# A change to a kernel

A Trainium2 kernel in raw Bass. Each change is traced through the code before it is run; then its result is given, and at the end why.

## The inputs

From the reference program:

~~~python
D_MODEL = 2048
BATCH = 1
SEQ = 256
DEPTH = 1
CONF_WIDTH = D_MODEL // 2
CONF_KERNEL = 31
SCONV_WIDTH = D_MODEL // 2
SCONV_KERNEL = 3
HEAD_DIM = 64
N_Q_HEADS = (D_MODEL // 2) // HEAD_DIM
N_KV_HEADS = 4
Q_WIDTH = N_Q_HEADS * HEAD_DIM
KV_WIDTH = N_KV_HEADS * HEAD_DIM
WINDOW = 128
BLOCK = 128
N_BRANCH = 3
D_FF = 4 * D_MODEL
RMS_EPS = 1e-6
LN_EPS = 1e-5
IN_SPLITS = (CONF_WIDTH, CONF_WIDTH,
             SCONV_WIDTH, SCONV_WIDTH, SCONV_WIDTH,
             Q_WIDTH, KV_WIDTH, KV_WIDTH,
             N_BRANCH * D_MODEL)
IN_WIDTH = sum(IN_SPLITS)
kernel_name = "hybrid_conformer_shortconv_swa_sink_block"
_drawn_inputs = setup_inputs
def setup_inputs(seed: int = 0) -> dict:
    key = jax.random.key(seed)
    ks = jax.random.split(key, 20)
    f32 = jnp.float32
    def nrm(k, shape, scale):
        return jax.random.normal(k, shape, f32) * scale
    return {
        "x": nrm(ks[0], (BATCH, SEQ, D_MODEL), 1.0),
        "norm_mix_g": 1.0 + nrm(ks[1], (DEPTH, D_MODEL), 0.02),
        "w_in": nrm(ks[2], (DEPTH, D_MODEL, IN_WIDTH), D_MODEL ** -0.5),
        "gate_b": nrm(ks[3], (DEPTH, N_BRANCH, D_MODEL), 0.02),
        "conf_dw": nrm(ks[4], (DEPTH, CONF_KERNEL, CONF_WIDTH), CONF_KERNEL ** -0.5),
        "conf_ln_g": 1.0 + nrm(ks[5], (DEPTH, CONF_WIDTH), 0.02),
        "conf_ln_b": nrm(ks[6], (DEPTH, CONF_WIDTH), 0.02),
        "w_conf_out": nrm(ks[7], (DEPTH, CONF_WIDTH, D_MODEL), CONF_WIDTH ** -0.5),
        "sconv_w": nrm(ks[8], (DEPTH, SCONV_KERNEL, SCONV_WIDTH), SCONV_KERNEL ** -0.5),
        "w_sconv_out": nrm(ks[9], (DEPTH, SCONV_WIDTH, D_MODEL), SCONV_WIDTH ** -0.5),
        "sinks": nrm(ks[10], (DEPTH, N_Q_HEADS), 0.5),
        "w_attn_out": nrm(ks[11], (DEPTH, Q_WIDTH, D_MODEL), Q_WIDTH ** -0.5),
        "w_mix_out": nrm(ks[12], (DEPTH, D_MODEL, D_MODEL), D_MODEL ** -0.5),
        "norm_ffn_g": 1.0 + nrm(ks[13], (DEPTH, D_MODEL), 0.02),
        "w_up": nrm(ks[14], (DEPTH, D_MODEL, D_FF), D_MODEL ** -0.5),
        "w_down": nrm(ks[15], (DEPTH, D_FF, D_MODEL), D_FF ** -0.5),
        "final_g": 1.0 + nrm(ks[16], (D_MODEL,), 0.02),
    }
def setup_inputs(seed=0):
    import zlib
    import numpy as np
    out = dict(_drawn_inputs(seed))
    spreads = {}
    factors = {'norm_mix_g': 2.852,
     'gate_b': 8.0,
     'conf_ln_g': 60.392,
     'conf_ln_b': 64.0,
     'sinks': 64.0,
     'norm_ffn_g': 11.644,
     'final_g': 8.469}
    for name, (base, spread) in spreads.items():
        noise = np.random.default_rng([zlib.crc32(name.encode()), seed]).standard_normal(out[name].shape)
        drawn = base * np.exp(spread * noise) if base else spread * noise
        out[name] = __import__('jax').numpy.asarray(drawn.astype(out[name].dtype))
    for name, factor in factors.items():
        out[name] = (out[name] * factor).astype(out[name].dtype)
    return out
~~~

## The kernel

This version passes the check below. Parts that the changes do not touch are left out, as marked.

~~~python
import concourse.bass as bass
from concourse import mybir
from contextlib import ExitStack
F32 = mybir.dt.float32
F32R = mybir.dt.float32r
ACT = mybir.ActivationFunctionType
ALU = mybir.AluOpType
AX = mybir.AxisListType
P = 128
D = 2048
SEQ = 256
FF = 4 * D
NT = D // P
W2 = D // 2
HT = W2 // P
TAPS = 31
# ... lines 17 to 19 left out
KVH = 4
KVW = KVH * HD
BLK = 128
SC = 3 * BLK
# ... lines 24 to 26 left out
COLS = 256
KT = 4
ROWS = KT * P
# ... lines 30 to 32 left out
DCOLS = 512
DKT = KT * COLS // DCOLS
DROWS = DKT * P
KDOWN = D // DROWS
NBLK = D // DCOLS
# ... lines 38 to 44 left out
class Phase:
    def __init__(self, name, trips, groups, slab0, group0):
        self.name, self.trips, self.slab0, self.group0 = name, trips, slab0, group0
        self.slabs = []
        for n, size in enumerate(groups):
            self.slabs += [(n, i, size) for i in range(size)]
        self.ngroups = len(groups)
        self.nslabs = len(self.slabs)
        assert self.nslabs % RING == 0
# ... lines 54 to 60 stand in the diff
        ph = phases[name] = Phase(name, trips, groups, s, g)
        s, g = s + trips * ph.nslabs, g + trips * ph.ngroups
    for name, trips, groups in (("up", 4, [KFULL] * 2), ("down", NBLK // 2, [KDOWN] * 2)):
        ph = phases[name] = Phase(name, trips, groups, s, g)
        s, g = s + trips * ph.nslabs, g + trips * ph.ngroups
    return phases
PH = plan()
TOKEN_ROWS = ("B", "C", "A", "mix", "down")
BRANCH = {"A": 0, "B": 1, "C": 2}
# ... lines 70 to 73 left out
TOTAL = PH["up"].slab0 + CHUNKS * CHUNK_SLABS
PAIR = [(0, 0), (0, 1), (1, 0), (1, 1), (0, 2), (1, 2), (0, 3), (1, 3), (0, 4), (1, 4), (0, 5), (1, 5)]
PAIR_ENDS = {False: [(0, 6), (1, 6), (0, 7), (1, 7)], True: [(0, 6), (0, 7), (1, 6), (1, 7)]}
P_BANK = {"P1": 0, "P6": 1, "P7": 2, "P5": 3}
# ... lines 78 to 101 stand in the diff
    if ph.name in ("mix", "down") and t:
        return ph, c, t - 1
    if ph.name == "up" and isinstance(t, int) and not (isinstance(c, int) and c == 0):
        return PH["down"], c - 1, PH["down"].trips - 1
    return None
CONV_SHORT = dict(enumerate([2, 2, 2, 1, 2, 2, 2, 0, 1, 1, 1, 0]))
CONV_B = dict(enumerate([1, 1, 2, 1, 0, 2, 2, 1, 1, 1, 2, 1]))
AT = {"scores": (2, 4), "top": (2, 4), "exp": ((3, 3), (6, 6)), "norm": (4, 7), "transpose": (6, 9),
# ... lines 110 to 120 stand in the diff
def walk(eng, body):
    def loop(name, c=0, first=0):
        with eng.Fori(first, PH[name].trips) as t:
            body(PH[name], c, t)
# ... lines 125 to 147 left out
def slab_of(ph, c, t, k):
    return ph.slab0 + k + t * ph.nslabs + c * CHUNK_SLABS
# ... lines 150 to 153 left out
def build(nc, x, norm_mix_g, w_in, gate_b, conf_dw, conf_ln_g, conf_ln_b, w_conf_out, sconv_w,
# ... lines 155 to 158 left out
    with ctx:
        def sb(name, shape, dt=F32):
            return ctx.enter_context(nc.sbuf_tensor(name, shape, dt))
        def sem(name):
            return ctx.enter_context(nc.semaphore(name))
# ... lines 164 to 167 left out
        h_hl = sb("h_hl", [P, NT, 2, SEQ], F32R)
# ... lines 169 to 171 left out
        GLU_AT = HT * 2 * SEQ
        CONV_AT = GLU_AT + HT * (PADL + SEQ)
        REGION = CONV_AT + HT * SEQ
        region = sb("region", [P, REGION])
        def view(name, whole, offset, shape, dt=F32):
            return nc.alloc_sbuf_tensor_at(name, shape, dt, offset=nc.lookup_mloc(whole).addr + 4 * offset)
# ... lines 178 to 180 left out
        m_hl = view("m_hl", region, 0, [P, NT, 2, SEQ], F32R)
# ... lines 182 to 190 left out
        w_forms = view("w_forms", merged, 0, [P, 2, 4, DCOLS], F32R)
        a_forms = view("a_forms", z_ba, 0, [P, 4, 2, 4, P], F32R)
        merged_tok = view("merged_tok", merged, 0, [P, 2, D])
        square = view("square", z_ba, D, [P, DCOLS])
        q_t = sb("q_t", [P, HT, SEQ])
        w_sums = view("w_sums", q_t, 0, [P, 4, DCOLS])
        k_dup = sb("k_dup", [P, KVH, SEQ])
        v_tok = sb("v_tok", [P, 2, KVW])
        pair = [sb(f"pair{i}", [P, 2, SEQ]) for i in range(3)]
        wide_gate = sb("wide_gate", [P, 2, DCOLS])
        second = view("second", wide_gate, 0, [P, 2, SEQ])
        gate = view("gate", wide_gate, DCOLS, [P, 2, SEQ])
        p_part = view("p_part", wide_gate, DCOLS, [P, DCOLS])
        gated = sb("gated", [P, 2, (TAPS3 - 1) + SEQ])
        bias_row = view("bias_row", gated, 0, [P, DCOLS])
        product = view("product", pair[0], 0, [P, DCOLS])
        probs = sb("probs", [P, 2, 2, SC])
        probs_t = sb("probs_t", [P, 2, SC])
        q_now = sb("q_now", [P, 2, SEQ])
        k_now = sb("k_now", [P, 1, SEQ])
# ... lines 211 to 216 stand in the diff
        rstd = sb("rstd", [P, SEQ])
        stat = sb("stat", [P, SEQ])
# ... lines 219 to 228 left out
        mix_stat = sb("mix_stat", [P, 4, 2])
        acc = ctx.enter_context(nc.psum_tensor("acc", [P, 8, 512], F32))
        aux = [acc[:, 4 + i, :] for i in range(4)]
        raw_full = [sem(f"raw_full{i}") for i in range(RING)]
        hi_done, lo_done, slab_used = sem("hi_done"), sem("lo_done"), sem("slab_used")
        half_copied, half_sum, evac_done = sem("half_copied"), sem("half_sum"), sem("evac_done")
# ... lines 235 to 240 left out
        glu_sig, glu_done, gated_done, short_step, z_b_f, z_b_hi, z_b_lo = (sem(n) for n in (
            "glu_sig", "glu_done", "gated_done", "short_step", "z_b_f", "z_b_hi", "z_b_lo"))
        conv_a, conv_b, conv_c = sem("conv_a"), sem("conv_b"), sem("conv_c")
        k_in, v_t, v_copied = sem("k_in"), sem("v_t"), sem("v_copied")
        q_ready, v_ready, s_ready, masked, top_step, exp_done, norm_step, t_ready, t_copied, o_ready, o_step = (
            sem(n) for n in ("q_ready", "v_ready", "s_ready", "masked", "top_step", "exp_done", "norm_step",
                             "t_ready", "t_copied", "o_ready", "o_step"))
# ... lines 248 to 253 stand in the diff
        hid_f, hid_hi, hid_lo = sem("hid_f"), sem("hid_hi"), sem("hid_lo")
        f_one, f_raw, f_hi, f_lo = sem("f_one"), sem("f_raw"), sem("f_hi"), sem("f_lo")
        t_raw, t_two, t_hi, t_lo = sem("t_raw"), sem("t_two"), sem("t_hi"), sem("t_lo")
        c_full, p_one, p_sum, p_last = sem("c_full"), sem("p_one"), sem("p_sum"), sem("p_last")
        gf_in, y_sq, y_gain = sem("gf_in"), sem("y_sq"), sem("y_gain")
        y_add = sem("y_add")
        sum3, var3, root3, rstd3, stored = (sem(n) for n in ("sum3", "var3", "root3", "rstd3", "stored"))
        half_ready = sem("half_ready")
        scaled = [sem(f"scaled{i}") for i in range(4)]
# ... lines 263 to 265 left out
        def both512(row):
            return row[:, None, :].to_broadcast((P, 2, DCOLS))
        def wide_rows(slab):
            return slab.rearrange("p (k b) n -> p k (b n)", k=DKT)
# ... lines 270 to 282 stand in the diff
            return (16 * (ph.slab0 // RING + k // RING + 1) + t * (16 * ph.nslabs // RING)
                    + c * (16 * CHUNK_SLABS // RING))
        @block.sync
        def _(sp):
            def load_x(i):
                cols = slice(*X_PARTS[i])
                sp.dma_start(y_tok[:, :, cols], x[0][:, cols].rearrange("(b p) n -> p b n", p=P)).then_inc(x_in[i], 16)
            def load_slab(ph, c, t, k):
                n, i, _ = order_of(ph, c, t)[k]
# ... lines 292 to 299 stand in the diff
                    row = i * DROWS
                else:
# ... lines 302 to 305 left out
                    step = DCOLS * 2 if ph.name in ("mix", "down") else COLS * (1 if ph.name in ("glu", "short") else 2)
                    col = t * step + starts[n]
                    row = i * (DROWS if ph.name in ("mix", "down") else ROWS)
                    if ph.name == "up":
                        col = c * D + col
                    if ph.name == "down":
                        row = c * D + row
# ... lines 313 to 321 left out
            def trip(ph, c, t):
                if ph == "v tokens":
                    return
                for k in range(ph.nslabs):
# ... lines 326 to 330 left out
                    if ph.name == "q" and k == 2 and t == 0:
                        sp.wait_ge(evac_done, PH["kv"].group0 + 1)
                        for half in range(2):
                            for odd in range(2):
# ... lines 335 to 348 stand in the diff
                rows(rows_a[:, :], norm_ffn_g[0].rearrange("(t p) -> t p", p=P), rows_in)
                rows(rows_b[0:8, :], conf_ln_g[0].rearrange("(t p) -> t p", p=P), rows_in)
                rows(rows_b[8:16, :], conf_ln_b[0].rearrange("(t p) -> t p", p=P), rows_in)
                rows(rows_b[16:40, :], sconv_w[0].rearrange("k (t p) -> (k t) p", p=P), rows_in)
# ... lines 353 to 359 left out
            for i in range(4):
                b, cols = i // 2, slice((i % 2) * W2, (i % 2 + 1) * W2)
# ... lines 362 to 379 left out
        def _(act):
            def hi(ph, c, t, k):
# ... lines 382 to 386 left out
                if not (isinstance(s, int) and s == 0):
                    act.wait_ge(slab_used, s)
                q = ahead % RING
                if ahead - 1 in quads(ph, c, t):
                    act.activation(half_rows(w_hi[:, q], 1), half_rows(w_raw[:, q], 1), ACT.Copy).then_inc(hi_done, 1)
                else:
                    act.activation(w_hi[:, q], w_raw[:, q], ACT.Copy).then_inc(hi_done, 1)
# ... lines 394 to 407 stand in the diff
                act.activation(y_square[:, :], y_tok[:, b, j * DCOLS:(j + 1) * DCOLS], ACT.Square,
                               accum_out=part_sq[:, 1, b, j:j + 1]).then_inc(y_sq, 1)
# ... lines 410 to 422 left out
            def x_squares(m):
                b, cols = m % 2, slice(m // 2 * W2, (m // 2 + 1) * W2)
# ... lines 425 to 470 left out
            def ln_hi(i):
                act.wait_ge(ln_v, 25 + 4 * i)
                act.activation(z_ba[:, 4 * i:4 * i + 4, 0, :], conv[:, 4 * i:4 * i + 4, :], ACT.Copy).then_inc(ln_act, 1)
            LN = {30: (ln_square, 0), 31: (ln_square, 1), 36: (ln_root,), 39: (ln_sigmoid, 0), 41: (ln_sigmoid, 1),
                  43: (ln_hi, 0), 44: (ln_hi, 1)}
            def merged_hi(j):
                for m in range(4):
                    tile = 4 * j + m
# ... lines 479 to 493 stand in the diff
                    tile = 4 * j + m
                    if m % 2 == 0:
                        act.wait_ge(r_t, 2 * j + m // 2 + 1)
                    act.activation(h_hl[:, tile, 0, :], mix_t(tile), ACT.Copy,
                                   scale=par[:, PR_G2 + tile:PR_G2 + tile + 1]).then_inc(r_hi, 1)
            def trip(ph, c, t):
# ... lines 500 to 505 stand in the diff
                        first_product(ph, c, t, k)
# ... lines 507 to 509 left out
                    if ph.name == "B":
                        if k == 0:
                            act.wait_ge(evac_done, PH["q"].group0 + 4)
# ... lines 513 to 528 left out
                    if ends and ph.name not in TOKEN_ROWS:
                        act.wait_ge(slab_used, slab_of(ph, c, t, k) + 1)
                        if not (isinstance(g, int) and g == 0):
                            act.wait_ge(half_sum, g)
                        b = bank(ph, n)
                        act.activation(second[:, :, :], acc[:, b:b + 2, SEQ:], ACT.Copy).then_inc(half_copied, 1)
                    if ph.name == "glu":
                        if ends and n == 1:
                            act.wait_ge(evac_done, g + 1)
                            act.activation(gate[:, :, :], pair[1][:, :, :], ACT.Sigmoid).then_inc(glu_sig, 1)
# ... lines 539 to 561 stand in the diff
                        for b in range(2):
                            if j or b:
# ... lines 564 to 566 left out
                    if ph.name == "up":
                        if isinstance(c, int) and c == 0 and isinstance(t, int) and t == 0 and k == 1:
                            mix_hi(NBLK - 1)
                            act.wait_ge(var2, 1)
                            act.activation(mix_stat[:, 2, :], mix_stat[:, 1, :], ACT.Sqrt).then_inc(root2, 1)
                        if ends:
                            j = t * 2 + n
# ... lines 574 to 580 stand in the diff
                        if k in (3, 4):
                            act.wait_ge(p_sum, P_SUMS * pair_of(ph, c, t))
# ... lines 583 to 591 left out
        def _(dve):
# ... lines 593 to 612 left out
            def forms_second(ph, c, t, k):
# ... lines 614 to 619 left out
                dve.tensor_tensor(w_sums[:, T4, :], half_rows(w_raw[:, x], 1), w_sums[:, T2, :],
                                  ALU.subtract).then_inc(t_raw, 1)
# ... lines 622 to 628 stand in the diff
                g = group_of(ph, c, t, 0)
                last = last_trip(ph, c, t)
                cols = [bass.ds(t * 2 * DCOLS + n * DCOLS, DCOLS) for n in range(2)]
                rows2 = y_tok[:, 1, bass.ds(t * 2 * DCOLS, 2 * DCOLS)].rearrange("p (n w) -> p n w", n=2)
                p6, p7, p5 = (acc[:, P_BANK[name], :] for name in ("P6", "P7", "P5"))
                read, count = (p_last, 1) if last else (half_sum, 2)
                dve.wait_ge(p_one, pair_of(ph, c, t) + 1)
                dve.wait_ge(slab_used, slab_of(ph, c, t, quads(ph, c, t)[-1] + 1) + 1)
# ... lines 637 to 650 left out
            def corner_sums(ph, c, t):
                for n in range(2):
                    cols = bass.ds(t * 2 * DCOLS + n * DCOLS, DCOLS)
# ... lines 654 to 656 left out
            def a_sums(made):
                first, second_k = (pair[1][:, e, 0:P] for e in range(2))
                third, fourth = (pair[1][:, e, P:SEQ] for e in range(2))
                form = [pair[2][:, f // 2, f % 2 * P:(f % 2 + 1) * P] for f in range(4)]
                if not (isinstance(made, int) and made == 0):
                    dve.wait_ge(f_lo, made)
                dve.tensor_tensor(form[S1], third, fourth, ALU.add).then_inc(f_one, 1)
                dve.tensor_tensor(form[S3], first, third, ALU.subtract).then_inc(f_raw, 1)
                dve.wait_ge(f_one, made * 2 + 1)
                dve.tensor_tensor(form[S2], form[S1], first, ALU.subtract).then_inc(f_one, 1)
                dve.wait_ge(f_one, made * 2 + 2)
                dve.tensor_tensor(form[S4], second_k, form[S2], ALU.subtract).then_inc(f_raw, 1)
            def a_forms_lo(made, hi_part, lo_part):
# ... lines 670 to 677 stand in the diff
                for b in range(2):
                    dve.tensor_tensor(yg_tok[:, b, cols], y_tok[:, b, cols], gf_row[:, cols], ALU.mult).then_inc(y_gain, 1)
# ... lines 680 to 810 left out
            def merged_lo(j):
                for m in range(4):
                    tile = 4 * j + m
                    dve.wait_ge(m_hi, tile + 2 - m % 2)
                    dve.tensor_tensor(m_hl[:, tile, 1, :], merged_t(tile), m_hl[:, tile, 0, :].bitcast(F32),
                                      ALU.subtract).then_inc(m_lo, 1)
# ... lines 817 to 867 left out
            def trip(ph, c, t):
# ... lines 869 to 872 left out
                for k in range(ph.nslabs):
                    if ph.name == "B":
# ... lines 875 to 877 left out
                        if k == 0:
                            dve.wait_ge(v_copied, 1)
                            dve.wait_ge(consts, 5)
                            dve.tensor_copy(v_now[:, :, :], v_tok[:, :, bass.ds(t * HD, HD)]).then_inc(v_ready, 1)
                        taps_b(t, k, 0)
                    if ph.name == "glu" and isinstance(t, int) and t == 0 and k == 4:
                        dve.wait_ge(root1, 1)
                        dve.reciprocal(mix_stat[:, 3, :], mix_stat[:, 2, :]).then_inc(inv1, 1)
                        dve.wait_ge(inv1, 1)
# ... lines 887 to 893 stand in the diff
                        token_sums(*trip_behind(ph, c, t))
                    if k + 4 in quads(ph, c, t):
# ... lines 896 to 913 left out
                    if ph.name == "glu" and isinstance(t, int) and t == 0:
# ... lines 915 to 927 left out
                        if k == 4:
                            dve.wait_ge(stat1, 1)
                            dve.tensor_copy(rstd[:, :], aux[0][:, 0:SEQ]).then_inc(rstd1, 1)
                            dve.wait_ge(rstd1, 1)
                            n, i, size = ph.slabs[3]
# ... lines 933 to 947 stand in the diff
                        continue
                    if ph.name == "up" and isinstance(c, int) and c == 0 and isinstance(t, int) and t == 0:
                        if k == 0:
                            dve.wait_ge(r_sq, 2 * NBLK)
                            dve.reduce_sum(mix_stat[:, 0, :], part_sq[:, 0, :, :], AX.X).then_inc(sum2, 1)
# ... lines 953 to 964 left out
                    if ph.name == "short":
# ... lines 966 to 968 left out
                        first = sum(CONV_SHORT[m] for m in range(k))
# ... lines 970 to 1036 left out
                    elif ph.name in BRANCH:
                        cols = bass.ds(t * DCOLS, DCOLS)
# ... lines 1039 to 1053 left out
                    elif ph.name == "up":
                        j = t * 2 + n
                        total(pair[n][:, :, :], both(rstd))
                        dve.wait_ge(evac_done, g + 1)
                        dve.scalar_tensor_tensor(pair[n][:, :, :], pair[n][:, :, :], 0.0, pair[n][:, :, :], ALU.max,
# ... lines 1059 to 1070 stand in the diff
                        j = t * 2 + n
                        cols = bass.ds(j * DCOLS, DCOLS)
                        for b, done in ((0, half_sum), (1, evac_done)):
                            dve.tensor_tensor(y_tok[:, b, cols], acc[:, bank(ph, n) + b, :], y_tok[:, b, cols],
                                              ALU.add).then_inc(done, 1)
            walk(dve, trip)
        @block.tensor
        def _(pe):
            def products(ph, c, t, k, act_hl):
# ... lines 1080 to 1085 left out
                for a in range(KT):
# ... lines 1087 to 1089 left out
                    kt = i * KT + a
                    first, final = kt == 0, kt == size * KT - 1
# ... lines 1092 to 1106 left out
            def products_as(ph, c, t, k, act_hl):
# ... lines 1108 to 1110 left out
                if i == 0:
                    pe.wait_ge(evac_done, g - 1)
                b = bank(ph, n)
                hi, lo = wide_rows(w_hi[:, q]), wide_rows(w_lo[:, q])
                order = [(a, m) for a in range(DKT) for m in range(2)]
# ... lines 1116 to 1122 stand in the diff
                    pe.matmul(acc[:, b + m, :], h_h, lo[:, a, :], start=False, stop=False)
                    last = pe.matmul(acc[:, b + m, :], h_l, hi[:, a, :], start=False, stop=final)
                last.then_inc(slab_used, 1)
            def closing_slabs(ph, c, t):
                for m in range(2):
                    for k in range(12, 16):
# ... lines 1129 to 1134 left out
                        for a in range(DKT):
                            kt = i * DKT + a
# ... lines 1137 to 1141 left out
                        if m:
                            last.then_inc(slab_used, 1)
                        elif i == size - 1:
                            last.then_inc(half_ready, 1)
            def products_quad(ph, c, t, k):
                s, i = slab_of(ph, c, t, k), order_of(ph, c, t)[k][1]
# ... lines 1148 to 1162 stand in the diff
                    return pe.matmul(acc[:, at, :], rows[1], columns[0], start=False, stop=stop)
                pe.wait_ge(lo_done, s + 1)
                product(4, whole(0, 2 * i + 1), loaded(w_x, 1), False, closing)
                pe.wait_ge(t_lo, quad * 2 + 1)
                last = product(5, whole(1, 2 * i + 1), summed(T4), False, closing)
# ... lines 1168 to 1179 stand in the diff
                product(P_BANK["P6"], form(S2), summed(T2), first, final)
                pe.wait_ge(t_lo, quad * 2 + 2)
                product(P_BANK["P7"], form(S3), summed(T3), first, final)
                product(P_BANK["P5"], form(S1), summed(T1), first, final).then_inc(slab_used, 1)
# ... lines 1184 to 1248 left out
            def trip(ph, c, t):
# ... lines 1250 to 1257 left out
                for k in range(ph.nslabs):
# ... lines 1259 to 1270 left out
                    if ph.name == "B":
                        for p in range(2):
                            if k == AT["scores"][p]:
                                scores(t, p)
                            if k == AT["transpose"][p]:
# ... lines 1276 to 1282 stand in the diff
                        elif ph.name == "C":
                            pe.wait_ge(o_step, 16)
                        else:
                            pe.wait_ge(ln_v, 31)
                    if ph.name == "C" and t * ph.nslabs + k == 28:
# ... lines 1288 to 1301 stand in the diff
                        pe.wait_ge(r_lo, KT * (i + 1))
                        if isinstance(c, int) and c == 0 and isinstance(t, int) and t == 0:
                            if k == 0:
                                pe.wait_ge(r_lo, 3 * KT)
# ... lines 1306 to 1323 left out
            def transpose_merged(j):
                pe.wait_ge(m_sum, 2 * NBLK + 2 * (j + 1))
                if j >= 2:
                    pe.wait_ge(m_lo, 4 * (j - 1))
                for m in range(4):
                    tile = 4 * j + m
                    for b in range(2):
                        last = transposed(merged_t(tile)[:, b * P:(b + 1) * P], merged_tok[:, b, tile * P:(tile + 1) * P])
                    if m % 2:
# ... lines 1333 to 1339 stand in the diff
                    pe.wait_ge(r_lo, 4 * (j - 1))
                for m in range(4):
# ... lines 1342 to 1366 left out
~~~

## The check

Each version is built for the chip and then run in the instruction-level simulator with its race detector on. The run must end, and the outputs must be finite and agree with the reference within bounds. A version can fail by a data race, a semaphore race, a deadlock, NaN or inf, wrong values, a read of memory that it has not written, or a refusal by the build. The simulator fills memory that was never written with NaN and refuses most reads of bytes that still belong to an earlier tile.

## Change 1, to the kernel above

~~~diff
--- before.py
+++ after.py
@@ -54,7 +54,7 @@
 def plan():
     rows = [("glu", 4, [KFULL] * 2), ("short", 4, [KFULL] * 3), ("kv", 1, [KFULL] * 2),
             ("q", 2, [KFULL] * 2),
-            ("B", NBLK, [KDOWN, KDOWN // 2]), ("C", NBLK, [KDOWN, KDOWN // 2]), ("A", NBLK, [KDOWN, KDOWN // 2]),
+            ("B", NBLK, [KDOWN, KDOWN // 2]), ("C", NBLK, [KDOWN, KDOWN // 2]), ("A", NBLK // 2, [KDOWN, KDOWN, KDOWN // 2, KDOWN // 2]),
             ("mix", NBLK // 2, [KDOWN] * 2)]
     phases, s, g = {}, 0, 0
     for name, trips, groups in rows:
@@ -78,24 +78,31 @@
 T1, T3, T2, T4 = range(4)
 S1, S2, S3, S4 = range(4)
 P_SUMS = 5
-MIX_QUADS = 3
+MIX_QUADS, GATE_QUADS = 3, 6
+H_FORMS, AHEAD_FORMS = 3, 6
 def last_trip(ph, c, t):
     return ph.name == "down" and isinstance(c, int) and c == CHUNKS - 1 and isinstance(t, int) and t == ph.trips - 1
 def order_of(ph, c, t):
+    if ph.name == "A":
+        return [(n, i, KDOWN) for n, i in PAIR + PAIR_ENDS[False]] + ph.slabs[16:]
     if not (ph.name == "down" or ph.name == "mix" and t == 0):
         return ph.slabs
     return [(n, i, KDOWN) for n, i in PAIR + PAIR_ENDS[last_trip(ph, c, t)]]
 def quads(ph, c, t):
-    if ph.name == "mix" and t == 0:
+    if ph.name == "A" or ph.name == "mix" and t == 0:
         return (6, 10, 14)
     if ph.name != "down":
         return ()
     return (6,) if last_trip(ph, c, t) else (6, 10, 14)
 def quad_of(ph, c, t, k):
     at = quads(ph, c, t).index(k)
-    return at if ph.name == "mix" else c * (3 * PH["down"].trips) + t * 3 + (at + MIX_QUADS)
+    if ph.name == "A":
+        return t * 3 + at
+    return GATE_QUADS + at if ph.name == "mix" else c * (3 * PH["down"].trips) + t * 3 + (at + GATE_QUADS + MIX_QUADS)
 def pair_of(ph, c, t):
-    return 0 if ph.name == "mix" else c * PH["down"].trips + (t + 1)
+    if ph.name == "A":
+        return t
+    return 2 if ph.name == "mix" else c * PH["down"].trips + (t + 3)
 def paired(ph, c, t):
     return bool(quads(ph, c, t)) and not last_trip(ph, c, t)
 def trip_behind(ph, c, t):
@@ -110,11 +117,14 @@
       "copy": (6, 9), "values": (8, 11), "out": 10}
 TAPS_SHORT, TAPS_B = sum(CONV_SHORT.values()), sum(CONV_B.values())
 assert TAPS_SHORT + TAPS_B == TAPS
-MIX_T = 2
+MERGED_AT = {("A", 1, 2): 0, ("A", 1, 4): 1, ("A", 1, 22): 2, ("mix", 0, 2): 3}
+FORMS_HI = {("C", 3, 10): 0, ("A", 0, 1): 1, ("A", 0, 8): 2, ("A", 1, 18): 3, ("mix", 0, 0): 4, ("mix", 0, 3): 5}
+FORMS_LO = {("C", 3, 11): 0, ("A", 0, 2): 1, ("A", 0, 9): 2, ("A", 1, 19): 3, ("mix", 0, 1): 4, ("mix", 0, 4): 5}
+H_SUMS = {("C", 3, 9): 0, ("A", 0, 0): 1, ("A", 0, 7): 2}
 MIX_AT = (4, 6, 10)
 MIX_SQ = (5, 6, 7, 15)
-def forms_at(ph, t):
-    return t - 1 if ph.name == "A" and t > 1 else NBLK - 1 if ph.name == "mix" and t == 0 else 0
+def step_of(table, ph, t, k):
+    return table.get((ph.name, t, k)) if isinstance(t, int) else None
 X_PARTS = ((0, 256), (256, 512), (512, 1024), (1024, 1536), (1536, 2048))
 WARM = 6
 WARM_GAP = 6
@@ -211,6 +221,12 @@
         v_now = sb("v_now", [P, 2, HD])
         assert [nc.lookup_mloc(b).addr - nc.lookup_mloc(probs).addr for b in (probs_t, q_now, k_now)] == [6144, 9216, 11264]
         mix_forms = view("mix_forms", probs, 0, [P, MIX_QUADS, 2, 4, P], F32R)
+        h_forms = view("h_forms", probs, 0, [P, H_FORMS, 2, 4, P], F32R)
+        gate_forms = view("gate_forms", region, GLU_AT, [P, 2, 4, DCOLS], F32R)
+        gates_x = view("gates_x", wide_gate, 0, [P, 2, DCOLS])
+        gates_y = view("gates_y", k_dup, 0, [P, 2, DCOLS])
+        bias_y = view("bias_y", v_tok, 0, [P, DCOLS])
+        gate_part = view("gate_part", pair[1], 0, [P, DCOLS])
         mask = sb("mask", [P, SC])
         ident = sb("ident", [P, P])
         ones = sb("ones", [P, P])
@@ -248,6 +264,7 @@
         ln_v, ln_pe, ln_act = sem("ln_v"), sem("ln_pe"), sem("ln_act")
         bias_in, gate_sig, m_sum, m_t, m_hi, m_lo, m_f = (sem(n) for n in (
             "bias_in", "gate_sig", "m_sum", "m_t", "m_hi", "m_lo", "m_f"))
+        g_bias, g_add, h_f = sem("g_bias"), sem("g_add"), sem("h_f")
         r_t, r_hi, r_sq, r_lo = sem("r_t"), sem("r_hi"), sem("r_sq"), sem("r_lo")
         sum2, var2, root2, inv2, diag2, stat2, rstd2 = (sem(n) for n in (
             "sum2", "var2", "root2", "inv2", "diag2", "stat2", "rstd2"))
@@ -270,13 +287,15 @@
         def x_turned(i):
             return (aux[0], aux[1], aux[2], acc[:, 2, :], acc[:, 3, :])[i % 5]
         def merged_t(tile):
-            return acc[:, (4 if tile < 3 * KT else 0) + tile // 2 % 4, tile % 2 * SEQ:(tile % 2 + 1) * SEQ]
+            return acc[:, tile // 2 % 4, tile % 2 * SEQ:(tile % 2 + 1) * SEQ]
         def mix_t(tile):
             return acc[:, tile // 2 % 4, tile % 2 * SEQ:(tile % 2 + 1) * SEQ]
         def bank(ph, n):
-            if ph.name in ("mix", "up", "down"):
-                return 4 + 2 * n
+            if ph.name in ("A", "mix", "up", "down"):
+                return 4 + 2 * (n % 2)
             return 2 * n if ph.ngroups == 3 else 2 * (n % 2)
+        def forms_of(ph):
+            return gate_forms if ph.name == "A" else w_forms
         def half_rows(slab, a):
             return wide_rows(slab)[:, a, :]
         def raw_count(ph, c, t, k):
@@ -292,8 +311,8 @@
                 s = slab_of(ph, c, t, k)
                 if ph.name in ("B", "C", "A"):
                     b = BRANCH[ph.name]
-                    col = t * DCOLS
-                    if n:
+                    col = (2 * t + n % 2 if ph.name == "A" else t) * DCOLS
+                    if n > (ph.name == "A"):
                         w = (w_conf_out, w_sconv_out, w_attn_out)[b]
                     else:
                         w, col = w_in, col + (C_G + b * D)
@@ -335,14 +354,17 @@
                                 sp.dma_start(k_dup[half * HD:(half + 1) * HD, odd:KVH:2, :],
                                              pair[0][odd * HD:(odd + 1) * HD, :, :]).then_inc(k_in, 16)
                     load_slab(ph, c, t, k)
-                    if ph.name in BRANCH and k == 4:
-                        load_bias(ph, t)
+                    if ph.name in ("B", "C") and k == 4:
+                        load_bias(ph, t, bias_row)
+                    if ph.name == "A" and k == 4:
+                        load_bias(ph, 2 * t, bias_row)
+                        load_bias(ph, 2 * t + 1, bias_y)
                     if ph.name == "down" and isinstance(c, int) and c == CHUNKS - 1 and t == 0 and k == 8:
                         sp.wait_ge(slab_used, slab_of(ph, c, 0, 0))
                         rows(gf_row[:, :], final_g[None, :].to_broadcast((P, D)), gf_in)
-            def load_bias(ph, t):
+            def load_bias(ph, t, row):
                 b = BRANCH[ph.name]
-                rows(bias_row[:, :], gate_b[0][b:b + 1, bass.ds(t * DCOLS, DCOLS)].to_broadcast((P, DCOLS)), bias_in)
+                rows(row[:, :], gate_b[0][b:b + 1, bass.ds(t * DCOLS, DCOLS)].to_broadcast((P, DCOLS)), bias_in)
             def rows(dst, src, done):
                 sp.dma_start(dst, src).then_inc(done, 16)
             def load_rows():
@@ -394,14 +416,17 @@
             def forms_hi(ph, c, t, k):
                 if k + 2 in quads(ph, c, t):
                     act.wait_ge(t_raw, quad_of(ph, c, t, k + 2) * 2 + 2)
-                    act.activation(w_forms[:, 0, 2:4, :], w_sums[:, 2:4, :], ACT.Copy).then_inc(t_hi, 1)
+                    act.activation(forms_of(ph)[:, 0, 2:4, :], w_sums[:, 2:4, :], ACT.Copy).then_inc(t_hi, 1)
                 if k + 1 in quads(ph, c, t):
-                    act.activation(w_forms[:, 0, 0:2, :], w_sums[:, 0:2, :], ACT.Copy).then_inc(t_hi, 1)
+                    act.activation(forms_of(ph)[:, 0, 0:2, :], w_sums[:, 0:2, :], ACT.Copy).then_inc(t_hi, 1)
             def first_product(ph, c, t, k):
-                if ph.name == "down":
+                if ph.name != "A" or t:
                     act.wait_ge(p_sum, P_SUMS * pair_of(ph, c, t))
+                if ph.name == "A":
+                    act.wait_ge(f_raw, 2 * (3 + t))
+                    act.wait_ge(f_one, 2 * (3 + t))
                 act.wait_ge(slab_used, slab_of(ph, c, t, k))
-                act.activation(p_part[:, :], acc[:, P_BANK["P1"], :], ACT.Copy).then_inc(p_one, 1)
+                act.activation((gate_part if ph.name == "A" else p_part)[:, :], acc[:, P_BANK["P1"], :], ACT.Copy).then_inc(p_one, 1)
             def y_squared(b, j, count):
                 if count:
                     act.wait_ge(y_sq, count)
@@ -479,15 +504,26 @@
                     if m % 2 == 0:
                         act.wait_ge(m_t, 2 * j + m // 2 + 1)
                     if m == 2 and j:
-                        if j > 1:
-                            act.wait_ge(f_one, 2 * (j - 1))
-                            act.wait_ge(f_raw, 2 * (j - 1))
-                        act.activation(pair[1][:, :, :].rearrange("p e n -> p (e n)"),
-                                       acc[:, (4 if tile < 3 * KT else 0) + tile // 2 % 4, :], ACT.Copy).then_inc(m_f, 1)
+                        act.wait_ge(f_one, 2 * (j + H_FORMS - 1))
+                        act.wait_ge(f_raw, 2 * (j + H_FORMS - 1))
+                        act.wait_ge(p_sum, P_SUMS * min(j, 2))
+                        act.activation(pair[1][:, :, :].rearrange("p e n -> p (e n)"), acc[:, tile // 2 % 4, :],
+                                       ACT.Copy).then_inc(m_f, 1)
                     act.activation(m_hl[:, tile, 0, :], merged_t(tile), ACT.Copy).then_inc(m_hi, 1)
-            def merged_forms_hi(j):
-                act.wait_ge(f_raw, 2 * j)
-                act.activation(mix_forms[:, j - 1, 0, :, :].rearrange("p f n -> p (f n)"),
+            def gate_copies(t):
+                for n, dst in enumerate((gates_x, gates_y)):
+                    if not n:
+                        act.wait_ge(m_sum, 2 * NBLK + 4 * t)
+                    act.wait_ge(c_full, t * 2 + n + 1)
+                    act.activation(dst[:, :, :], acc[:, 4 + 2 * n:6 + 2 * n, :], ACT.Copy).then_inc(evac_done, 1)
+            def gate_sigmoids(t, n):
+                for b in range(2):
+                    act.wait_ge(g_bias, t * 4 + 2 * n + b + 1)
+                    g = (gates_x, gates_y)[n][:, b, :]
+                    act.activation(g, g, ACT.Sigmoid).then_inc(gate_sig, 1)
+            def forms_hi_of(made):
+                act.wait_ge(f_raw, 2 * made + 2)
+                act.activation((h_forms, mix_forms)[made // 3][:, made % 3, 0, :, :].rearrange("p f n -> p (f n)"),
                                pair[2][:, :, :].rearrange("p e n -> p (e n)"), ACT.Copy).then_inc(f_hi, 1)
             def mix_hi(j):
                 for m in range(4):
@@ -500,6 +536,8 @@
                 if ph == "v tokens":
                     return
                 for k in range(ph.nslabs):
+                    if ph.name == "A" and k == 15:
+                        gate_copies(t)
                     hi(ph, c, t, k)
                     forms_hi(ph, c, t, k)
                     if quads(ph, c, t) and k == quads(ph, c, t)[-1] + 1:
@@ -539,23 +577,23 @@
                     if ph.name == "short" and ends and n == 2:
                         act.wait_ge(z_b_f, t + 1)
                         act.activation(z_ba[:, bass.ds(t * 2, 2), 0, :], pair[2][:, :, :], ACT.Copy).then_inc(z_b_hi, 1)
-                    if ph.name in BRANCH and n == 1 and i == 0:
+                    if ph.name == "A" and k in (18, 20):
+                        gate_sigmoids(t, (k - 18) // 2)
+                    if ph.name in ("B", "C") and n == 1 and i == 0:
                         gates(ph, t)
                     if ph.name == "C" and t * ph.nslabs + k in LN:
                         step, *part = LN[t * ph.nslabs + k]
                         step(*part)
-                    if ph.name == "A" and k == MIX_T and t:
-                        merged_hi(t - 1)
-                    if ph.name == "mix" and k == MIX_T and t == 0:
-                        merged_hi(NBLK - 1)
-                    if ph.name in ("A", "mix") and k == MIX_T + 1 and forms_at(ph, t):
-                        merged_forms_hi(forms_at(ph, t))
+                    if step_of(MERGED_AT, ph, t, k) is not None:
+                        merged_hi(step_of(MERGED_AT, ph, t, k))
+                    if step_of(FORMS_HI, ph, t, k) is not None:
+                        forms_hi_of(step_of(FORMS_HI, ph, t, k))
                     if ph.name == "mix" and t and k in MIX_AT:
                         mix_hi(MIX_AT.index(k))
                     if ph.name == "mix" and t and k in MIX_SQ:
                         j = MIX_SQ.index(k)
                         if j < 2:
-                            act.wait_ge(p_sum, P_SUMS)
+                            act.wait_ge(p_sum, 3 * P_SUMS)
                         else:
                             act.wait_ge(half_sum, g + 1)
                             act.wait_ge(evac_done, g + 1)
@@ -574,7 +612,7 @@
                             act.wait_ge(hid_f, c * 8 + j + 1)
                             act.activation(m_hl[:, bass.ds(j * 2, 2), 0, :], pair[n][:, :, :], ACT.Copy).then_inc(hid_hi, 1)
                             if n:
-                                act.wait_ge(f_raw, c * 8 + t * 2 + (2 * MIX_QUADS + 2))
+                                act.wait_ge(f_raw, c * 8 + t * 2 + (2 * AHEAD_FORMS + 2))
                                 act.activation(a_forms[:, bass.ds(t, 1), 0, :, :].rearrange("p o f n -> p (o f n)"),
                                                pair[2][:, :, :].rearrange("p e n -> p (e n)"), ACT.Copy).then_inc(f_hi, 1)
                     if last_trip(ph, c, t):
@@ -622,7 +660,7 @@
             def forms_lo(ph, c, t, k, part):
                 dve.wait_ge(t_hi, quad_of(ph, c, t, k) * 2 + part + 1)
                 two = slice(2, 4) if part == 0 else slice(0, 2)
-                dve.tensor_tensor(w_forms[:, 1, two, :], w_sums[:, two, :], w_forms[:, 0, two, :].bitcast(F32),
+                dve.tensor_tensor(forms_of(ph)[:, 1, two, :], w_sums[:, two, :], forms_of(ph)[:, 0, two, :].bitcast(F32),
                                   ALU.subtract).then_inc(t_lo, 1)
             def token_sums(ph, c, t):
                 base = P_SUMS * pair_of(ph, c, t)
@@ -670,8 +708,61 @@
                 dve.wait_ge(f_hi, made + 1)
                 dve.tensor_tensor(lo_part, pair[2][:, :, :].rearrange("p e n -> p (e n)"), hi_part.bitcast(F32),
                                   ALU.subtract).then_inc(f_lo, 1)
-            def merged_forms_lo(j):
-                a_forms_lo(j - 1, *(mix_forms[:, j - 1, h, :, :].rearrange("p f n -> p (f n)") for h in range(2)))
+            def forms_lo_of(made):
+                a_forms_lo(made, *((h_forms, mix_forms)[made // 3][:, made % 3, h, :, :].rearrange("p f n -> p (f n)")
+                                   for h in range(2)))
+            def h_sums(made):
+                tiles = slice(4 * made + 6, 4 * made + 8)
+                if made:
+                    dve.wait_ge(f_one, 2 * made)
+                    dve.wait_ge(f_raw, 2 * made)
+                dve.tensor_tensor(pair[1][:, :, :], h_hl[:, tiles, 0, :].bitcast(F32), h_hl[:, tiles, 1, :].bitcast(F32),
+                                  ALU.add).then_inc(h_f, 1)
+                dve.wait_ge(h_f, made + 1)
+                a_sums(made)
+            def gate_sums(t, step):
+                p6, p7, p5 = (acc[:, P_BANK[name], :] for name in ("P6", "P7", "P5"))
+                at = P_SUMS * t
+                adds = t * 4
+                if step == 0:
+                    dve.wait_ge(p_one, t + 1)
+                    dve.wait_ge(evac_done, PH["A"].group0 + 4 * t + 2)
+                    dve.wait_ge(slab_used, slab_of(PH["A"], 0, t, 15) + 1)
+                    dve.tensor_tensor(gates_x[:, 0, :], gate_part[:, :], gates_x[:, 0, :], ALU.add).then_inc(g_add, 1)
+                    dve.tensor_tensor(gates_y[:, :, :], both512(p5), gates_y[:, :, :], ALU.add).then_inc(p_sum, 1)
+                    dve.wait_ge(g_add, adds + 1)
+                    dve.tensor_tensor(gate_part[:, :], p6, gate_part[:, :], ALU.add).then_inc(p_sum, 1)
+                    dve.wait_ge(p_sum, at + 2)
+                    dve.tensor_tensor(gates_y[:, 0, :], gate_part[:, :], gates_y[:, 0, :], ALU.add).then_inc(p_sum, 1)
+                    dve.wait_ge(p_sum, at + 3)
+                    dve.tensor_tensor(gate_part[:, :], p7, gate_part[:, :], ALU.add).then_inc(p_sum, 1)
+                if step == 1:
+                    dve.wait_ge(p_sum, at + 4)
+                    dve.tensor_tensor(gates_x[:, 1, :], gate_part[:, :], gates_x[:, 1, :], ALU.add).then_inc(g_add, 2)
+                    dve.tensor_tensor(gates_y[:, 1, :], gate_part[:, :], gates_y[:, 1, :], ALU.add).then_inc(p_sum, 1)
+                if step:
+                    n = step - 1
+                    g, row = ((gates_x, bias_row), (gates_y, bias_y))[n]
+                    if n:
+                        dve.wait_ge(p_sum, at + 5)
+                    else:
+                        dve.wait_ge(bias_in, 16 * (2 * NBLK + 2 * t + 2))
+                        dve.wait_ge(g_add, adds + 3)
+                    for b in range(2):
+                        dve.scalar_tensor_tensor(g[:, b, :], g[:, b, :], mix_stat[:, 3, b:b + 1], row[:, :], ALU.mult,
+                                                 ALU.add).then_inc(g_bias, 1)
+            def merge(t, n):
+                j = 2 * t + n
+                cols, g = slice(j * DCOLS, (j + 1) * DCOLS), PH["A"].group0 + 4 * t + 2 + n
+                dve.wait_ge(slab_used, slab_of(PH["A"], 0, t, 19 + 4 * n) + 1)
+                for b, done, count in ((0, half_sum, 2), (1, evac_done, 1)):
+                    dve.wait_ge(gate_sig, 2 * j + (4 * NBLK + b + 1))
+                    m = merged_tok[:, b, cols]
+                    dve.wait_ge(m_sum, 2 * NBLK + 2 * j + b)
+                    dve.tensor_tensor(product[:, :], acc[:, 4 + 2 * n + b, :], (gates_x, gates_y)[n][:, b, :],
+                                      ALU.mult).then_inc(done, count)
+                    dve.wait_ge(done, PH["A"].group0 + 4 * t + 2 + 2 * n if not b else g + 1)
+                    dve.tensor_tensor(m, m, product[:, :], ALU.add).then_inc(m_sum, 1)
             def gains(j):
                 cols = slice(j * DCOLS, (j + 1) * DCOLS)
                 dve.wait_ge(gf_in, 16)
@@ -887,7 +978,7 @@
                         spread_diagonal(diag1)
                     if k + 3 in quads(ph, c, t):
                         forms_second(ph, c, t, k + 3)
-                    if k == 15 and paired(ph, c, t):
+                    if k == 15 and paired(ph, c, t) and ph.name != "A":
                         corner_sums(ph, c, t)
                     lo(ph, c, t, k)
                     if k == 0 and trip_behind(ph, c, t):
@@ -933,15 +1024,22 @@
                             s, g, ends = slab_of(ph, c, t, 3), group_of(ph, c, t, n), True
                         if k == 7:
                             parameters()
-                    if ph.name == "A" and k == MIX_T and t:
-                        merged_lo(t - 1)
-                    if ph.name == "mix" and k == MIX_T and t == 0:
-                        merged_lo(NBLK - 1)
-                    if ph.name in ("A", "mix") and k == MIX_T and forms_at(ph, t):
-                        dve.wait_ge(m_f, forms_at(ph, t))
-                        a_sums(forms_at(ph, t) - 1)
-                    if ph.name in ("A", "mix") and k == MIX_T + 2 and forms_at(ph, t):
-                        merged_forms_lo(forms_at(ph, t))
+                    if step_of(FORMS_LO, ph, t, k) is not None:
+                        forms_lo_of(step_of(FORMS_LO, ph, t, k))
+                    if step_of(H_SUMS, ph, t, k) is not None:
+                        h_sums(step_of(H_SUMS, ph, t, k))
+                    if step_of(MERGED_AT, ph, t, k) is not None:
+                        j = step_of(MERGED_AT, ph, t, k)
+                        merged_lo(j)
+                        if j:
+                            dve.wait_ge(m_f, j)
+                            a_sums(j + H_FORMS - 1)
+                    if ph.name == "A":
+                        if k in (16, 17, 18):
+                            gate_sums(t, k - 16)
+                        if k in (19, 23):
+                            merge(t, (k - 19) // 4)
+                        continue
                     if ph.name == "mix" and t and k in MIX_AT:
                         mix_lo(MIX_AT.index(k))
                     if ph.name == "mix" and t == 0:
@@ -1059,12 +1157,12 @@
                                                  ALU.mult).then_inc(hid_f, 1)
                         if n:
                             dve.wait_ge(hid_f, c * 8 + j + 1)
-                            a_sums(c * 4 + t + MIX_QUADS)
+                            a_sums(c * 4 + t + AHEAD_FORMS)
                         dve.wait_ge(hid_hi, c * 8 + j + 1)
                         dve.tensor_tensor(m_hl[:, bass.ds(j * 2, 2), 1, :], pair[n][:, :, :],
                                           m_hl[:, bass.ds(j * 2, 2), 0, :].bitcast(F32), ALU.subtract).then_inc(hid_lo, 1)
                         if n:
-                            a_forms_lo(c * 4 + t + MIX_QUADS,
+                            a_forms_lo(c * 4 + t + AHEAD_FORMS,
                                        *(a_forms[:, bass.ds(t, 1), h, :, :].rearrange("p o f n -> p (o f n)")
                                          for h in range(2)))
                     else:
@@ -1116,7 +1214,7 @@
                 for a, m in order:
                     kt = i * DKT + a
                     first, final = kt == 0, kt == size * DKT - 1
-                    if paired(ph, c, t):
+                    if paired(ph, c, t) and n < 2:
                         final = (n, i, a, m) == (1, KDOWN - 2, DKT - 1, 1)
                     h_h, h_l = (act_hl[:, kt, h, m * P:(m + 1) * P] for h in range(2))
                     pe.matmul(acc[:, b + m, :], h_h, hi[:, a, :], start=first, stop=False)
@@ -1148,15 +1246,16 @@
                 quad, first, final = quad_of(ph, c, t, k), k == quads(ph, c, t)[0], k == quads(ph, c, t)[-1]
                 closing = final and not last_trip(ph, c, t)
                 w_x, w_y = k % RING, (k + 1) % RING
-                stored = i // 2 - 1 if ph.name == "mix" else i // 2
+                stored = i // 2 if ph.name == "down" else i // 2 - 1
+                forms = {"A": h_forms, "mix": mix_forms, "down": a_forms}[ph.name]
                 def whole(b, kt):
-                    return [m_hl[:, kt, h, b * P:(b + 1) * P] for h in range(2)]
+                    return [(h_hl if ph.name == "A" else m_hl)[:, kt, h, b * P:(b + 1) * P] for h in range(2)]
                 def form(f):
-                    return [(mix_forms if ph.name == "mix" else a_forms)[:, stored, h, f, :] for h in range(2)]
+                    return [forms[:, stored, h, f, :] for h in range(2)]
                 def loaded(slot, a):
                     return half_rows(w_hi[:, slot], a), half_rows(w_lo[:, slot], a)
                 def summed(f):
-                    return w_forms[:, 0, f, :], w_forms[:, 1, f, :]
+                    return forms_of(ph)[:, 0, f, :], forms_of(ph)[:, 1, f, :]
                 def product(at, rows, columns, start, stop):
                     pe.matmul(acc[:, at, :], rows[0], columns[0], start=start, stop=False)
                     pe.matmul(acc[:, at, :], rows[0], columns[1], start=False, stop=False)
@@ -1168,12 +1267,14 @@
                 if closing:
                     last.then_inc(c_full, 1)
                 pe.wait_ge(lo_done, s + 2)
-                pe.wait_ge(f_lo, stored + 1 if ph.name == "mix" else c * 4 + (MIX_QUADS + stored + 1))
+                pe.wait_ge(f_lo, c * 4 + (stored + 1 + {"A": 0, "mix": H_FORMS, "down": AHEAD_FORMS}[ph.name]))
                 last = product(6, form(S4), loaded(w_y, 1), False, closing)
                 if closing:
                     last.then_inc(c_full, 1)
                 if first and ph.name == "mix":
                     pe.wait_ge(m_lo, NT)
+                elif first and ph.name == "A":
+                    pe.wait_ge(*((m_lo, NT // 2) if t else (evac_done, ph.group0)))
                 elif first:
                     pe.wait_ge(p_sum, pair_of(ph, c, t) * P_SUMS)
                 product(P_BANK["P1"], whole(0, 2 * i), loaded(w_x, 0), first, final).then_inc(slab_used, 1)
@@ -1276,7 +1377,9 @@
                                 transposes(t, p)
                             if k == AT["values"][p]:
                                 values(t, p)
-                    if ph.name in BRANCH and n:
+                    if ph.name == "A" and t == 0 and k == 0:
+                        pe.wait_ge(ln_v, 12)
+                    if ph.name in BRANCH and n > (ph.name == "A"):
                         operand = OPERAND[ph.name]
                         if ph.name == "B":
                             pe.wait_ge(z_b_lo, 4)
@@ -1288,14 +1391,12 @@
                         sum_over_partitions(ln_v, 4, ln_pe)
                     if ph.name == "C" and t * ph.nslabs + k == 36:
                         sum_over_partitions(ln_v, 11, ln_pe)
-                    if ph.name == "A" and k == MIX_T and t:
-                        transpose_merged(t - 1)
-                    if ph.name == "mix" and k == MIX_T and t == 0:
-                        transpose_merged(NBLK - 1)
+                    if step_of(MERGED_AT, ph, t, k) is not None:
+                        transpose_merged(step_of(MERGED_AT, ph, t, k))
                     if ph.name in ("mix", "down"):
                         operand = m_hl
                     if ph.name == "mix":
-                        pe.wait_ge(m_lo, max(2 * (i + 1), 3 * KT if t == 0 and k == 0 else 0))
+                        pe.wait_ge(m_lo, 2 * (i + 1))
                         if t and k in MIX_AT:
                             transpose_mix(MIX_AT.index(k))
                     if ph.name == "up":
@@ -1333,7 +1434,7 @@
                         last.then_inc(m_t, 1)
             def transpose_mix(j):
                 if j < 2:
-                    pe.wait_ge(p_sum, P_SUMS)
+                    pe.wait_ge(p_sum, 3 * P_SUMS)
                 else:
                     pe.wait_ge(evac_done, PH["mix"].group0 + j + 1)
                 if j >= 2:
~~~

### Trace

1. The hunks in order.
   - plan(): A becomes 2 trips of groups [8, 8, 4, 4].
   - order_of, quads, quad_of, pair_of: A gets quads 6, 10, 14, and the mix and down numbering shifts.
   - Tables MERGED_AT, FORMS_HI, FORMS_LO, H_SUMS replace MIX_T.
   - Views h_forms (probs), gate_forms (region), gates_x (wide_gate), gates_y (k_dup), bias_y (v_tok), gate_part (pair[1]); semaphores g_bias, g_add, h_f.
   - bank, merged_t: A on banks 4-7, the merged transposes on banks 0-3.
   - sync: weight columns and two bias rows for A.
   - ACT: forms_hi, first_product, merged_hi, gate_copies, gate_sigmoids.
   - DVE: forms_lo_of, h_sums, gate_sums, merge.
   - PE: products_quad with h_forms, changed waits.

2. Sizes. D = 2048 and DROWS = 256 give KDOWN = 8 and NBLK = 4. A was 4 trips of 12 slabs and 2 groups; it is now 2 of 24 and 4. Both give 48 slabs and 8 groups, so slab0 and group0 of mix do not move. RING is left out, and the assertion checks the 24 slabs against it.

3. Quads of A. PAIR gives order index 6 = (0, 3), 10 = (0, 5), 14 = (0, 7), so i = 3, 5, 7 and stored = i // 2 - 1 = 0, 1, 2. `whole(0, 2 * i)` reads tiles 6, 10, 14. h_sums reads `slice(4 * made + 6, 4 * made + 8)`, which is 6-7, 10-11, 14-15. The pairs match.

4. Do the views fit? h_forms is 3*2*4*128 = 3072 floats, or 12288 bytes. The asserted chain ends at 11264 + 1024 = 12288. gates_y needs 1024 floats and k_dup has 4*256; bias_y needs 512 and v_tok has 2*256. All fit exactly.

5. gate_forms occupies 4096 floats from GLU_AT = 4096, the same bytes as m_hl tiles 8 to 15. Could merged_hi(2) overwrite it while a quad still reads? That write is at (A, 1, 22) and waits `m_t`. PE raises m_t from transposes issued after the quad at k = 14, and the Trainium skill's TensorE page states that matmuls start and complete in program order. That closes the overlap with PE's reads. What else lives in conv and GLU at that time depends partly on omitted lines.

6. evac_done in A. gate_copies adds 2 per trip and each merge adds 1 through b = 1, so 4 per trip. products_as waits `g - 1`: for n = 2, group0 + 4t + 1, which is the copy of banks 4-5. For n = 0 of trip 1 it is group0 + 3, the first merge of trip 0. half_sum gains 2 per merge, 4 per trip, and its wait `group0 + 4 * t + 2 + 2 * n` equals the value after each one.

7. gates_x reuse between trips: `act.wait_ge(m_sum, 2 * NBLK + 4 * t)`. Each trip makes two merges of two m_sum increments, so 4, and trip 1 waits for all of trip 0's readers. This agrees with merge's own `2 * NBLK + 2 * j + b`.

8. The algebra of gate_sums. Banks 4 to 7 hold the partial corners C11, C21, C12, C22. C11 gains P1; both halves of gates_y gain P5; gate_part becomes P1 + P6 and is added to C12; with P7 added it goes to C21 and C22. T4 is the loaded half minus T2, so the plus sign on C21 is right.

9. p_sum in gate_sums. Increments per trip: gates_y, gate_part + P6, gates_y[0], gate_part + P7, gates_y[1], five in all = P_SUMS. With `at = P_SUMS * t`, the waits at+2, at+3, at+4, at+5 each follow the matching increment.

10. g_add in gate_sums, run by hand. It is a new semaphore, created in this diff, so its uses are the printed ones. Step 0 does `.then_inc(g_add, 1)` on gates_x[:, 0]; step 1 does `.then_inc(g_add, 2)` on gates_x[:, 1]; step 2 does none. A trip therefore adds 3. The base is `adds = t * 4`.
   - Trip 0: adds = 0. After step 0 the value is 1 and `wait_ge(g_add, adds + 1)` passes at 1. After step 1 it is 3 and `wait_ge(g_add, adds + 3)` passes at 3. The trip ends at 3.
   - Trip 1: adds = 4. Step 0 raises the value to 4, then DVE waits for 5.

11. Can anything supply the missing count? Every increment of g_add is on DVE, inside gate_sums, and the next one is in step 1, behind the stuck wait. No other engine touches it. Is step 0 reached in trip 1? `range` of A is NBLK // 2 = 2 and `if k in (16, 17, 18)` has no condition on t, so it is. DVE stops for good at trip 1, k = 16.

12. What follows: gate_sums(1, 0) never gives p_sum 7, so g_bias never reaches 5, and ACT waits there in gate_sigmoids(1, 0). merge(1, n) never runs, so m_sum stays at 12 and PE's transpose_merged(2), which needs 2 * 4 + 6 = 14, waits too. The output is never completed.

13. The remaining places, for an earlier fault. gate_part is written at k = 15 after `f_raw` and `f_one` reach 2 * (3 + t): 6 in trip 0 after made 0 to 2, and 8 in trip 1 after a_sums(3) at k = 4. merged_hi(1) waits p_sum 5 and merged_hi(2) p_sum 10, so pair[1] is not overwritten under gate_sums. gates_x[:, 1] is ordered by adds + 3 in trip 0. `pe.wait_ge(ln_v, 12)` guards banks 4-7 against the layer-norm sums, whose reads are in omitted lines.

14. Weighing. One certain fault was found: g_add advances 3 per trip while its waits count 4, so DVE waits for 5 at value 4 in the second trip on every schedule. Nothing printed shows a fault in trip 0 that comes before it. The forecast is a deadlock.

Verdict before the run: it deadlocks (chance of passing: 3 in 100).

### Result

The version deadlocked.

~~~text
DeadlockException: Deadlock detected!
simulate(): machine quiescent with 12 timeline(s) still parked — deadlock:
  Core 0: DVE waits for an instruction of its own.
  The program has branches, so an instruction said to be still to come may never run.
  Core 0: DVE is stuck at I-5418 (TensorTensor, kernel.py:734): g_add (Sem169) is 4 and must be >= 5. DVE I-5426 (TensorTensor, kernel.py:741) would add 2, but comes 5 instructions after this wait, on the same engine.
  Core 0: ACT is stuck at I-2365 (Activation, kernel.py:523): g_bias (Sem168) is 4 and must be >= 5. DVE I-5430 (TensorScalarPtr, kernel.py:752) would add 1, but comes 8 instructions after I-5418, where DVE is stuck; 3 more instructions would add to it.
  Core 0: PL is stuck at I-12741 (EventSemaphore, just after kernel.py:399): barrier_Pool_Activation_PE_DVE_SP_gather (Sem96) is 
~~~

## Trying a fix

Step 10 found this fault: DVE's stuck I-5418 is the second-trip `g_add` wait, at 4 against 5, and I-5426 is step 1's `+2` behind it. ACT's `g_bias` 4 against 5 follows. The base must count three per trip.

~~~diff
--- before.py
+++ after.py
@@ -724,5 +724,5 @@
                 p6, p7, p5 = (acc[:, P_BANK[name], :] for name in ("P6", "P7", "P5"))
                 at = P_SUMS * t
-                adds = t * 4
+                adds = t * 3
                 if step == 0:
                     dve.wait_ge(p_one, t + 1)
~~~

With base 3, trip 1 waits for 4 after its first add and 6 after its second, exactly the totals reached; trip 0 is unchanged. The later printed counts for g_bias, gate_sig, m_sum and f_lo also close. The remaining risk is a hidden fault after this point, in trip 1 or the handover to mix, where some waits are left out. Chance of passing: 85 in 100.

The patched version passed the check.

The pass confirms that the base of `g_add` was the only fault the check met: trip 1, the move to mix and the later phases all completed in the simulator; the patched version was not run on a chip. The patch cures the fault. Both waits still follow the adds they guard, no order is added, and no overlap or part of the change is given up. The printed lines show no other place to mend.

## Why change 1 failed

The deciding rule is arithmetic in the code: for a wait to cover exactly the adds of its own trip and those before, its base must grow per trip by what one trip adds to the semaphore. A base that grows faster asks for too high a count, which is never reached where the add that would supply it stands behind the wait, as here; one that grows more slowly can let the wait pass early, which is a fault where nothing else keeps the order. The change itself created `g_add`, `gate_sums` and its waits, so no earlier count protected them. A chip would hang too: the Trainium skill's page on debugging hangs names an unsatisfiable semaphore wait as a cause. Not run on a chip.

The trace in hindsight. The cause was right, and steps 10 and 11 decided it. Step 12's ACT stall is confirmed by the message.

Step 12's claim that PE waits at `transpose_merged(2)` is not confirmed: the printed message does not reach PE, and with DVE stopped at k = 16 PE may stall sooner on `lo_done`; the slab wait and DVE's lookahead are left out. Steps 2 (RING), 5 (other contents of the region) and 13 (layer-norm reads of the banks) rested in part on left-out lines. The patched version's pass settles them in the simulator only.

To carry over. When a new semaphore is waited on with a per-trip base, add up its increments over one trip, counting those above 1, and compare the sum with the multiplier; a first trip with base 0 hides a wrong one.
